# A change to a kernel

A Trainium2 kernel in raw Bass. Each change is traced through the code before it is run; then its result is given, and at the end why.

## The inputs

From the reference program:

~~~python
D_MODEL = 1024
BATCH = 1
SEQ = 512
DEPTH = 1
DEC_BATCH = 8
DEC_SEQ = 8
PAST_LEN = 256
PAGE_SIZE = 128
N_HEADS = 8
N_KV = 2
GROUP = N_HEADS // N_KV
HEAD_DIM = 64
ATTN_W = N_HEADS * HEAD_DIM
KV_W = N_KV * HEAD_DIM
CMP_LEN = 32
CMP_STRIDE = 16
SEL_LEN = 64
N_SEL = 8
WINDOW = 512
Q_BLOCK = 128
FORCE_BONUS = 1000.0
CONV_CH = D_MODEL // 2
CONV_WIDTH = 31
D_FF = 2816
FFN_CONV_WIDTH = 3
IN_W = ATTN_W + 6 * KV_W + 3 * N_HEADS + 2 * CONV_CH + 2 * D_MODEL
EPS = 1e-6
NEG = -1e30
TINY = 1e-30
kernel_name = "nsa_conformer_gated_hybrid_step"
~~~

The reference program's inputs, by name, type and shape:

~~~text
x_prompt: float32 [1, 512, 1024]
x_sample: float32 [8, 8, 1024]
cache_kv: float32 [1, 20, 128, 4, 2, 64]
state_kv_win: float32 [1, 8, 256, 2, 2, 64]
state_conv: float32 [1, 8, 30, 512]
state_ffn: float32 [1, 8, 2, 5632]
page_table: int32 [8, 2]
norm_mix_pre: float32 [1, 1024]
norm_mix_post: float32 [1, 1024]
norm_ffn_pre: float32 [1, 1024]
norm_ffn_post: float32 [1, 1024]
w_in: float32 [1, 1024, 4376]
w_phi_k: float32 [1, 2048, 64]
b_phi_k: float32 [1, 64]
w_phi_v: float32 [1, 2048, 64]
b_phi_v: float32 [1, 64]
w_attn_out: float32 [1, 512, 1024]
conv_w: float32 [1, 31, 512]
conv_b: float32 [1, 512]
conv_ln_g: float32 [1, 512]
conv_ln_b: float32 [1, 512]
w_conv_out: float32 [1, 512, 1024]
w_out: float32 [1, 1024, 1024]
w_up: float32 [1, 1024, 5632]
ffn_conv_w: float32 [1, 3, 5632]
ffn_conv_b: float32 [1, 5632]
w_down: float32 [1, 2816, 1024]
~~~

## The kernel

This version passes the check below. Parts that the changes do not touch are left out, as marked.

~~~python
from contextlib import ExitStack
import concourse.bass as bass
from concourse import mybir
F32 = mybir.dt.float32
F32R = mybir.dt.float32r
BF16 = mybir.dt.bfloat16
I32 = mybir.dt.int32
ALU = mybir.AluOpType
ACT = mybir.ActivationFunctionType
AX = mybir.AxisListType
P = 128
D = 1024
KT = D // P
SEQ = 512
DB, DT = 8, 8
NS = DB * DT
NT = SEQ + NS
TT = 5
HALF = NT // 2
PAST = 256
PAGE = 128
NPG = DB * PAST // PAGE
HEADS, KVH, G, HD = 8, 2, 4, 64
CL, CS = 32, 16
NCP = (SEQ - CL) // CS + 1
NCS = (PAST + DT - CL) // CS + 1
CC_T = SEQ + DB * PAST
NCALL = (CC_T - CL) // CS + 1
CH = 512
CT = CH // P
CW = 31
HIST = CW - 1
SB_S = HIST + DT
EXT = HIST + SEQ + DB * SB_S
FF = 2816
FT = FF // P
FW = 3
UEXT = 2 + SEQ + DB * (2 + DT)
CEXT = UEXT - 2
EPS = 1e-6
NEG = -1e30
TINY = 1e-30
OFF_KV = 512
OFF_GATE = OFF_KV + 6 * 128
OFF_GLU = OFF_GATE + 24
OFF_MRG = OFF_GLU + 2 * CH
IN_W = OFF_MRG + 2 * D
ROWS = [P] * 4 + [NS]
P_FW = 0
P_CW = P_FW + FW * 2 * FT
P_FB = P_CW + CW * CT
P_CB = P_FB + 2 * FT
P_GPRE = P_CB + CT
P_GFFN = P_GPRE + KT
P_LNG = P_GFFN + KT
P_LNB = P_LNG + CT
P_ALL = P_LNB + CT
S_GLU = 0
S_KV = S_GLU + 2 * CT
S_Q = S_KV + 6
S_GATE = S_Q + 4
S_G1 = S_GATE + 1
S_G0 = S_G1 + KT
S_MRG = S_G0 + KT
S_OUT = S_MRG + KT
S_UP = S_OUT + KT
S_DOWN = S_UP + 2 * FT
S_END = S_DOWN + FT
KV_SLOT = (2, 3, 0, 4, 1, 5)
S_CMP_K = S_KV + 1
S_CST = S_KV + 4
S_TOK = S_Q
S_GTOK = S_G1 + 1
S_GSEL = S_G1 + 3
S_VC = S_G1 + 5
LN_MEAN, LN_XC, LN_SQ, LN_VAR, LN_TAKE = (13, 29), (14, 30), (15, 31), (45, 47), (46, 48)
SEQ_GROUPS = [(0, 3), (3, 3), (6, 2)]
AHEAD = 1
def slot_dmas(s):
    if S_Q <= s < S_GATE:
        return 2
    if S_MRG <= s < S_OUT:
        return 3
    return 1
def raw_value(s):
    return 16 * sum(slot_dmas(x) for x in range(s % 2, s + 1, 2))
UNITS = [(4 + hf, 0, g, c) for hf in range(2) for c in (0, 1, 2) for g in range(KVH)]
UNITS += [(i, r, g, c) for i in (3, 2, 1, 0) for r in range(G) for c in (1, 2) for g in range(KVH)]
NU = len(UNITS)
NPAIR = NU // 2
LAST = [max(n for n, u in enumerate(UNITS) if u[0] == q) for q in range(6)]
LN_ADD = (4, 6, 8, 36, 38, 40)
LN_ROOT, LN_NORM, LN_SWISH = NU, NU, NU + 6
FIRST = [min(n for n, u in enumerate(UNITS) if u[0] == q) for q in range(6)]
def taps_by(s, s0):
    done = sum(3 if t < S_G1 else 2 for t in range(s0, s))
    return CW * done // (3 * (S_G1 - s0) + 2 * KT)
def place(q):
    return 5 - q if q < 4 else q - 4
FILL = [(2, 2)] * 6 + [(1, 1)] * 16 + [(2, 1), (2, 1), (2, 0)] * 2 + [(2, 2)] * 10 + [(4, 4), (2, 2), (2, 2)]
def fill_at(p, place):
    x = sum(a + b for a, b in FILL[:p])
    return (x, x + FILL[p][0]) if place == 0 else (x + FILL[p][0], x + sum(FILL[p]))
FILL_END = [min(p for p in range(len(FILL)) if fill_at(p, 1)[1] >= 8 * (j + 1)) for j in range(2 * KT)]
assert sum(a + b for a, b in FILL) == 16 * KT and len(FILL) == NPAIR + 3
assert all(fill_at(p, 1)[1] == 8 * (j + 1) for j, p in enumerate(FILL_END))
def width(n):
    q, _, _, c = UNITS[n]
    return (q + 1) * P if q < 4 else (DB * NCS if c == 0 else PAST + NS)
def build_layer(nc, x_prompt, x_sample, cache_kv, state_kv_win, state_conv, state_ffn, page_table,
# ... lines 111 to 116 left out
    with ctx:
        base = (nc.sbuf_base + 63) // 32 * 32
        def at(name, shape, dt, col):
            return nc.alloc_sbuf_tensor_at(name, shape, dt, offset=base + 4 * col)
        A = 0
        B = A + 2 * KT * NT
        C = B + 6 * 1024
        DD = C + 4 * NT
        E = DD + 6 * NT
        FV = E + TT * 768
        GK = FV + NPG * P
        H = GK + 2 * DB * PAST
        I = H + NPG * P
        J = I + 4096 + 2 * CC_T + 2 * 768
        K = J + CT * EXT + CT * NT + 8
# ... lines 132 to 138 left out
        qT = at("qT", [P, G, NT], F32, C)
# ... lines 140 to 161 left out
        sc = at("sc", [P, HEADS, NCP], F32, I + 9728)
# ... lines 163 to 201 left out
        used = [K]
        def small(name, shape, dt=F32):
            cols = 1
            for d in shape[1:]:
                cols *= d
            if dt == BF16:
                cols = (cols + 1) // 2
            t = at(name, shape, dt, used[0])
            used[0] += (cols + 7) // 8 * 8
            return t
# ... lines 212 to 218 left out
        rsel = small("rsel", [P, G])
        cneg = small("cneg", [P, 4, NCP])
        c01 = small("c01", [P, 4, NCP])
        mean_w = small("mean_w", [P, P])
        par = small("par", [P, P_ALL])
        bphi = small("bphi", [P, 2])
        ss = small("ss", [P, TT])
        ssh = small("ssh", [P, 2, TT])
        rstd = small("rstd", [P, TT])
        nmax = small("nmax", [P, NU])
        esum = small("esum", [P, NU])
        rinv = small("rinv", [P, NU])
        gtok = small("gtok", [P, TT, 24])
        gsel4 = small("gsel4", [P, 2, 6, G])
        gsel = small("gsel", [P, 2, 6])
        kcmp = small("kcmp", [P, NCP + DB * NCS])
        vcmpT = small("vcmpT", [P, NCP + DB * NCS])
        vcp = small("vcp", [NCP, P])
        vcs = small("vcs", [DB * NCS, P])
        qs = small("qs", [P, 2, P])
        cmax = small("cmax", [P, HEADS])
        csum = small("csum", [P, HEADS])
        cgate = small("cgate", [P, HEADS])
        ptab = small("ptab", [1, NPG], I32)
        pT3 = at("pT3", [P, 512], F32, used[0])
        sfT = small("sfT", [P, 2 * FT, 2 * DB])
        pT_at = [pT[:, 0, :], pT[:, 1, :], pT[:, 2, :], pT3[:, :]]
        assert base + 4 * used[0] <= nc.sbuf_usable_end, (base + 4 * used[0], nc.sbuf_usable_end)
        ps = ctx.enter_context(nc.psum_tensor("ps", [P, 8, 512], F32))
        pf = ps[:, :, :].rearrange("p b n -> p (b n)")
        LO = 512 - HALF
        def pair(q, a=0, b=NT, m=P):
            return pf[0:m, 1024 * q + LO + a:1024 * q + LO + b]
        def sem(name):
            return ctx.enter_context(nc.semaphore(name))
        raw_in = [sem("raw_in0"), sem("raw_in1")]
        hi_done = sem("hi_done")
        lo_done = sem("lo_done")
        slot_used = sem("slot_used")
        par_in = sem("par_in")
        scv_in = sem("scv_in")
        x_in = [sem(f"x_in{i}") for i in range(TT)]
        ptab_in = sem("ptab_in")
        bphi_in = sem("bphi_in")
        page_in = [sem("page_in0"), sem("page_in1")]
        phi_in = sem("phi_in")
        pool_init = sem("pool_init")
        const_ok = sem("const_ok")
        par_t = sem("par_t")
        par_ok = sem("par_ok")
# ... lines 269 to 288 left out
        kv_ok = sem("kv_ok")
        cc_ok = sem("cc_ok")
        q_ok = sem("q_ok")
        gt_ok = sem("gt_ok")
        mid_t = sem("mid_t")
        gtok_ok = sem("gtok_ok")
        g1_ok = sem("g1_ok")
        g0_full = sem("g0_full")
        g0_ev = sem("g0_ev")
        ktok_t = sem("ktok_t")
        ktok_ok = sem("ktok_ok")
        cst_t = sem("cst_t")
        cst_ok = sem("cst_ok")
        cst_out = sem("cst_out")
        kv_out = sem("kv_out")
        win_out = sem("win_out")
        cmp_mm = sem("cmp_mm")
        cmp_ok = sem("cmp_ok")
        vc_t = sem("vc_t")
        vc_ok = sem("vc_ok")
        rsel_ok = sem("rsel_ok")
        gsel_mm = sem("gsel_mm")
        gsel_ok = sem("gsel_ok")
        qs_ok = sem("qs_ok")
        s_full = sem("s_full")
        nmax_ok = sem("nmax_ok")
        exp_ok = sem("exp_ok")
        rinv_ok = sem("rinv_ok")
        scaled = sem("scaled")
        pt_full = sem("pt_full")
        pt_part = sem("pt_part")
        pt_ok = sem("pt_ok")
        pt_odd = sem("pt_odd")
        pt_half = sem("pt_half")
        pv_done = sem("pv_done")
        cs_half = sem("cs_half")
        cs_full = sem("cs_full")
        cs_step = sem("cs_step")
        ce_in = sem("ce_in")
        ce_ok = sem("ce_ok")
        pc_ok = sem("pc_ok")
        pct_full = sem("pct_full")
        pct_ok = sem("pct_ok")
        oh_ok = sem("oh_ok")
        ol_ok = sem("ol_ok")
        ln_mean = sem("ln_mean")
        ln_sum = sem("ln_sum")
        ln_xc = sem("ln_xc")
        ln_sq = sem("ln_sq")
        ln_var = sem("ln_var")
        ln_step = sem("ln_step")
        ln_rs = sem("ln_rs")
        ln_xn = sem("ln_xn")
        silu_ok = sem("silu_ok")
# ... lines 343 to 409 left out
        def out_w(st):
            if st < 2:
                b = (S_OUT + st) % 2
                return wh[:, b, :], wl[:, b, :]
            if st < 4:
                return wo1[:, st - 2, 0, :], wo1[:, st - 2, 1, :]
            if st < 6:
                return wo2[:, st - 4, 0, :], wo2[:, st - 4, 1, :]
            return wo3[:, st - 6, :], wo3[:, 2, :] if st == 6 else wo4[:, :]
        def out_ps(i):
            q = 1024 * (i if i < 4 else 2)
            return pf[0:ROWS[i], q:q + D]
        def z2_ps(i):
            q = 1024 * (0, 1, 3, 1, 3)[i]
            return pf[:, q:q + KT * ROWS[i]].rearrange("p (k t) -> p k t", t=ROWS[i])
        def z2_piece(n):
            i, a, b, h, c0 = ((0, 0, P, 0, 0), (1, 0, P, 0, P), (2, 0, 32, 0, 2 * P), (2, 32, P, 1, 0),
                              (3, 0, P, 1, 96), (4, 0, NS, 1, 96 + P))[n]
            return i, z2_ps(i)[:, :, a:b], z2[:, h, 0, :, c0:c0 + b - a], z2[:, h, 1, :, c0:c0 + b - a]
        def tap(c, l, part):
            w = par[:, P_CW + l * CT + c:P_CW + l * CT + c + 1]
            if part == 0:
                return w, ext[:, c, l:l + SEQ], yc[:, c, 0:SEQ]
            return (w, ext[:, c, HIST + SEQ:EXT].rearrange("p (b t) -> p b t", t=SB_S)[:, :, l:l + DT],
                    yc[:, c, SEQ:NT].rearrange("p (b t) -> p b t", t=DT))
# ... lines 435 to 440 left out
            def ring_free(s):
                sp.wait_ge(hi_done, s - 1)
                sp.wait_ge(lo_done, s - 1)
            def col_tile(s, v, c0, n=P):
                if s >= 2:
                    ring_free(s)
                dst = rawk[:, s % 2] if n == P else raw[:, s % 2, 0:KT * n].rearrange("p (k n) -> p k n", n=n)
                sp.dma_start(dst, v[:, :, c0:c0 + n]).then_inc(raw_in[s % 2], 16)
# ... lines 449 to 497 left out
        def _(pool):
            pool.sem_inc(h_mul, AHEAD)
            pool.dma_start(ptab[:, :], page_table.rearrange("b j -> (b j)").unsqueeze(0)).then_inc(ptab_in, 16)
            init = [0]
            def fill(t, v):
                pool.wait_ge(pool_init, init[0])
                nc.gpsimd.memset(t, v).then_inc(pool_init, 1)
                init[0] += 1
            def select(t, op, fillv, b0, pattern, cm):
                pool.wait_ge(pool_init, init[0])
                nc.gpsimd.affine_select(out=t, in_=t, compare_op=op, fill=fillv, base=b0, pattern=pattern,
                                        channel_multiplier=cm).then_inc(pool_init, 1)
                init[0] += 1
            fill(ident[:, :], 0.0)
            select(ident[:, :], ALU.not_equal, 1.0, 0, [[-1, P]], 1)
            pool.wait_ge(pool_init, init[0])
            nc.gpsimd.tensor_copy(identb[:, :], ident[:, :]).then_inc(const_ok, 1)
            pool.wait_ge(ptab_in, 16)
            def load_page(n):
                if n >= 2:
                    pool.wait_ge(past_t, n - 1)
                    pool.wait_ge(vcopy, 2 * (n - 1))
                pg = pool.value_load(ptab[0:1, n:n + 1], min_val=0, max_val=cache_kv.shape[1] - 1)
                pool.dma_start(page[:, n % 2, 0:512], cache_v[bass.ds(pg, 1)].rearrange("a t n -> (a t) n"))\
                    .then_inc(page_in[n % 2], 16)
                pool.dma_start(page[:, n % 2, 512:768], swin_v[n]).then_inc(page_in[n % 2], 16)
            load_page(0)
            load_page(1)
            fill(causal[:, :], 0.0)
            select(causal[:, :], ALU.is_ge, NEG, 0, [[-1, P]], 1)
            fill(rowsel[:, :, :], 1.0)
            for g in range(KVH):
                select(rowsel[g * HD:(g + 1) * HD, :, :].rearrange("k h p -> k (h p)"), ALU.is_equal, 0.0, 0,
                       [[-DT, DB], [0, G], [-1, DT]], 1)
            fill(newmask[:, :], 0.0)
            for g in range(KVH):
                rows = slice(g * HD, (g + 1) * HD)
                select(newmask[rows, :], ALU.is_ge, NEG, 0, [[-1, NS]], 1)
                select(newmask[rows, :], ALU.is_ge, NEG, DT - 1, [[DT, DB], [0, DT]], -1)
            fill(cmpmask[:, :], 0.0)
            for g in range(KVH):
                rows = slice(g * HD, (g + 1) * HD)
                select(cmpmask[rows, :], ALU.is_ge, NEG, 0, [[-DT, DB], [0, NCS]], 1)
                select(cmpmask[rows, :], ALU.is_ge, NEG, DT - 1, [[DT, DB], [0, NCS]], -1)
            fill(rselT[:, :], 1.0)
            select(rselT[:, :], ALU.is_equal, 0.0, 0, [[0, 4], [-1, G], [0, DT]], 1)
            fill(cneg[:, :, :], 0.0)
            select(cneg[:, :, :], ALU.is_ge, NEG, 1 - CL, [[P, 4], [-CS, NCP]], 1)
            fill(c01[:, :, :], 1.0)
            select(c01[:, :, :], ALU.is_ge, 0.0, 1 - CL, [[P, 4], [-CS, NCP]], 1)
            fill(phi[:, :, :], 0.0)
            pool.wait_ge(pool_init, init[0])
            nc.gpsimd.memset(mean_w[:, :], 1.0 / CH).then_inc(const_ok, 1)
            def load_phi(w):
                for g in range(KVH):
                    pool.dma_start(phi[g * HD:(g + 1) * HD, :, g * HD:(g + 1) * HD],
                                   w[0].rearrange("(l h) e -> h l e", h=HD)).then_inc(phi_in, 16)
            load_phi(w_phi_k)
            for g in range(KVH):
                for q, b in enumerate((b_phi_k, b_phi_v)):
                    pool.dma_start(bphi[g * HD:(g + 1) * HD, q:q + 1], b[0].unsqueeze(1)).then_inc(bphi_in, 16)
            for n in range(NPG):
                pool.wait_ge(page_in[n % 2], 32 * (n // 2 + 1))
                nc.gpsimd.tensor_copy(vsel[:, n, :], page[:, n % 2, 384:512]).then_inc(vcopy, 1)
                nc.gpsimd.tensor_copy(vwin[:, n, :], page[:, n % 2, 640:768]).then_inc(vcopy, 1)
                if n + 2 < NPG:
                    load_page(n + 2)
            pool.dma_start(wins_v[:, 0:PAST, :], state_kv_win[0].rearrange("b t a g h -> b t (a g h)"))\
                .then_inc(win_out, 16)
            for j in range(2):
# ... lines 568 to 572 left out
            for l in range(1, CW):
                pool.wait_ge(conv_prod, 2 * (l + 1))
                if l > 1:
                    pool.wait_ge(conv_3, l - 1)
                nc.gpsimd.tensor_tensor(yc[:, CT - 1, :], yc[:, CT - 1, :], cprod[:, l % 3, :], ALU.add)\
                    .then_inc(conv_3, 1)
            pool.wait_ge(gsel_ok, 1)
            for n, (q, r, g, c) in enumerate(UNITS):
# ... lines 581 to 585 left out
                if n in LN_ADD:
# ... lines 587 to 597 left out
                    nc.gpsimd.tensor_tensor(lnv[:, :], src[:, 0, :] if j % 3 == 0 else lnv[:, :], src[:, j % 3 + 1, :],
                                            ALU.add).then_inc(ln_sum, 1)
            pool.wait_ge(c_step, 2 * CT)
            pool.wait_ge(m_attn, 1)
# ... lines 602 to 636 left out
        def _(act):
# ... lines 638 to 648 left out
            def hi(s):
                act.wait_ge(raw_in[s % 2], raw_value(s))
                if s >= 2:
                    act.wait_ge(slot_used, s - 1)
                n = KT * 24 if s == S_GATE else 1024
                nc.scalar.copy(wh[:, s % 2, 0:n], raw[:, s % 2, 0:n]).then_inc(hi_done, 1)
            for t in range(TT + 1):
                if t < TT:
# ... lines 657 to 667 left out
            hi(0)
            hi(1)
            act.wait_ge(par_ok, 2)
            act.wait_ge(sq_done, TT)
            for k in range(KT):
                act.wait_ge(z_full, k + 1)
                nc.scalar.activation(zh[:, k, :], pf[:, 1024 * (k % 4):1024 * (k % 4) + NT], ACT.Copy,
                                     scale=par[:, P_GPRE + k:P_GPRE + k + 1]).then_inc(zhi_ok, 1)
            def cmp_bias(j):
                dst = (kcmp, vcmpT)[j]
                act.wait_ge(cmp_mm, j + 1)
                bk = 4
                nc.scalar.activation(dst[:, 0:NCP], ps[:, bk, 0:NCP], ACT.Identity, bias=bphi[:, j:j + 1])\
                    .then_inc(cmp_ok, 1)
                nc.scalar.activation(
                    dst[:, NCP:].rearrange("p (b n) -> p b n", n=NCS),
                    ps[:, bk, SEQ // CS:SEQ // CS + DB * PAST // CS].rearrange("p (b n) -> p b n", b=DB)[:, :, 0:NCS],
                    ACT.Identity, bias=bphi[:, j:j + 1]).then_inc(cmp_ok, 1)
            def state_rows_out():
                act.wait_ge(vcopy, 2 * NPG)
                act.wait_ge(cst_t, 1)
                nc.scalar.copy(cst[96:96 + HIST, 2, :], ps[0:HIST, 5, :]).then_inc(cst_ok, 1)
                for q, (_, nb) in enumerate(SEQ_GROUPS):
                    act.wait_ge(cst_t, q + 2)
                    nc.scalar.copy(cst[0:nb * SB_S, q, :], ps[0:nb * SB_S, (6, 7, 4)[q], :]).then_inc(cst_ok, 1)
                act.wait_ge(cst_ok, 4)
                act.dma_start(conv_prompt[0, 0], cst[96:96 + HIST, 2, :]).then_inc(cst_out, 16)
                for b in range(DB):
                    r0 = (b % 3) * SB_S + DT
                    act.dma_start(conv_sample[0, b], cst[r0:r0 + HIST, b // 3, :]).then_inc(cst_out, 16)
            def kv_rows(i):
                act.wait_ge(ktok_t, i + 1)
                b0 = (6 if i < 4 else 4) * 512
                nc.scalar.copy(ktok[0:ROWS[i], i, :], pf[0:ROWS[i], b0:b0 + 768]).then_inc(ktok_ok, 1)
            def kv_rows_out(i):
                act.wait_ge(ktok_ok, i + 1)
                act.dma_start(kvp_v[i * P:(i + 1) * P, :], ktok[:, i, 0:512]).then_inc(kv_out, 16)
                act.dma_start(winp_v[i * P:(i + 1) * P, :], ktok[:, i, 512:768]).then_inc(kv_out, 16)
# ... lines 706 to 722 left out
            def cmp_exp(i):
                act.wait_ge(ce_in, i + 1)
                if i >= 1:
                    act.wait_ge(pc_ok, i)
                nc.scalar.activation(se[:, :, :], sc[:, :, :], ACT.Exp).then_inc(ce_ok, 1)
            for s in range(S_G0):
                act.wait_ge(slot_used, s + 1)
# ... lines 730 to 737 left out
                elif s < S_Q:
                    nc.scalar.copy(kvT[:, KV_SLOT[s - S_KV], :], pair(e % 2)).then_inc(kv_ok, 1)
                elif s < S_GATE:
                    nc.scalar.mul(qT[:, s - S_Q, :], pair(e % 2), HD ** -0.5).then_inc(q_ok, 1)
                elif s == S_GATE:
                    nc.scalar.activation(gT[:, :], pair(e % 2, m=24), ACT.Sigmoid).then_inc(gt_ok, 1)
# ... lines 744 to 762 left out
                if s == S_GATE:
                    act.wait_ge(q_ok, G)
                    nc.scalar.copy(qs[:, :, :].rearrange("p h (b r t) -> p (h b) r t", r=G, t=DT),
                                   qT[:, :, SEQ:NT].rearrange("p r (b t) -> p b r t", t=DT)).then_inc(qs_ok, 1)
                if s == S_GTOK:
                    act.wait_ge(mid_t, 1)
                    nc.scalar.copy(gtok[:, 0:4, :], ps[:, 5, 0:96].rearrange("p (i c) -> p i c", c=24))\
                        .then_inc(gtok_ok, 1)
                    nc.scalar.copy(gtok[0:NS, 4, :], ps[0:NS, 5, 96:120]).then_inc(gtok_ok, 1)
                if s == S_VC:
                    act.wait_ge(vc_t, 1)
                    nc.scalar.copy(vcp[:, :], ps[0:NCP, 6, 256:256 + P]).then_inc(vc_ok, 1)
                    nc.scalar.copy(vcs[:, :], ps[0:DB * NCS, 6, 384:384 + P]).then_inc(vc_ok, 1)
            def gate_out(j):
                t = j // 2
# ... lines 778 to 785 left out
                else:
                    act.wait_ge(pv_done, LAST[5] + 1)
                nc.scalar.copy(g0_at[t][:, (j % 2) * HALF:(j % 2 + 1) * HALF], ps[:, 3, 0:HALF]).then_inc(g0_ev, 1)
            act.wait_ge(cst_out, 16 * (1 + DB))
            act.wait_ge(conv_3, CW - 1)
            for n in range(NU + 7):
                if n < NU:
# ... lines 793 to 795 left out
                    nc.scalar.activation(probs_at[n % 4][:, 0:width(n)], ps[:, n % 3, 0:width(n)], ACT.Exp,
                                         bias=nmax[:, n:n + 1], accum_out=esum[:, n:n + 1]).then_inc(exp_ok, 1)
                m = n - 4
                if 0 <= m < NU and m % 2:
# ... lines 800 to 803 left out
                    if q < 4:
                        nc.scalar.copy(pT_at[m % 4][:, 0:width(m)], ps[:, 4 + m % 2, 0:width(m)]).then_inc(pt_odd, 1)
                    elif c == 0:
                        nc.scalar.copy(pT_at[m % 4][0:DB * NCS, 0:P], ps[0:DB * NCS, 4 + m % 2, 0:P])\
                            .then_inc(pt_odd, 1)
                    else:
                        nc.scalar.copy(pT_at[m % 4][:, 0:PAST], ps[:, 4 + m % 2, 0:PAST]).then_inc(pt_half, 1)
                        nc.scalar.copy(pT_at[m % 4][0:NS, PAST:PAST + P], ps[0:NS, 4 + m % 2, PAST:PAST + P])\
                            .then_inc(pt_odd, 1)
# ... lines 813 to 855 left out
            def gate_0(m):
                if m >= 2:
                    act.wait_ge(m_sum, m - 1)
                nc.scalar.activation(ms[:, m % 2, 0, :], g0_at[m], ACT.Sigmoid).then_inc(m_sig, 1)
# ... lines 860 to 866 left out
            for st in range(2, 8):
                s = S_OUT + st
                act.wait_ge(raw_in[s % 2], raw_value(s))
                act.wait_ge(slot_used, S_MRG)
                nc.scalar.copy(out_w(st)[0], raw[:, s % 2, :]).then_inc(hi_done, 1)
            def square(i, half, s_end, junk_i, done):
                if half == 1 and i < TT - 1:
                    act.wait_ge(o_tile if s_end == S_UP else d_tile, i + 1)
                else:
                    act.wait_ge(slot_used, s_end)
                m = ROWS[i]
                nc.scalar.activation(junk_i[0:m], ps[0:m, (half * TT + i) % 8, :], ACT.Square,
                                     accum_out=ssh[0:m, half, i:i + 1]).then_inc(done, 1)
            def square_out(i):
                act.wait_ge(o_tile, i + 1)
                m = ROWS[i]
                nc.scalar.activation(hb[0:m, i, :], out_ps(i), ACT.Square, accum_out=ss[0:m, i:i + 1]).then_inc(o_sq, 1)
            def root_out(i):
                act.wait_ge(rs2_step, 2 * i + 2)
                m = ROWS[i]
                nc.scalar.activation(rstd[0:m, i:i + 1], ss[0:m, i:i + 1], ACT.Sqrt).then_inc(rs2, 1)
            def square_x1(i):
                act.wait_ge(x1_ok, i + 1)
                m = ROWS[i]
                nc.scalar.activation(hb[0:m, i, :], x1[0:m, i, :], ACT.Square,
                                     accum_out=ss[0:m, i:i + 1]).then_inc(sq3, 1)
            def root_x1(i):
                act.wait_ge(rs3_step, 2 * i + 2)
                m = ROWS[i]
                nc.scalar.activation(rstd[0:m, i:i + 1], ss[0:m, i:i + 1], ACT.Sqrt).then_inc(rs3, 1)
            def z2_high(n):
                i, src, high, _ = z2_piece(n)
                act.wait_ge(z2_full, i + 1)
                if n < 3:
                    act.wait_ge(slot_used, S_OUT + 4)
                else:
                    act.wait_ge(o_tile, TT)
                if n == 3:
                    act.wait_ge(z2_ok, 3)
                nc.scalar.copy(high, src).then_inc(z2_hi, 1)
            for t in range(6):
                if t < 3:
# ... lines 909 to 931 left out
            with act.Fori(0, FT) as i:
                for j in range(2):
                    b = (S_UP + j) % 2
                    act.wait_ge(raw_in[b], 16 * i + raw_value(S_UP + j + 2))
                    act.wait_ge(slot_used, 2 * i + (S_UP + j + 1))
                    nc.scalar.copy(wh[:, b, :], raw[:, b, :]).then_inc(hi_done, 1)
                    act.wait_ge(cv_step, 6 * i + AHEAD)
                    nc.scalar.copy(u[:, j, 2:2 + SEQ], pair(j, 0, SEQ)).then_inc(u_ev[j], 1)
                    nc.scalar.copy(u[:, j, 2 + SEQ:UEXT].rearrange("p (b t) -> p b t", t=DT + 2)[:, :, 2:DT + 2],
                                   pair(j, SEQ, NT).rearrange("p (b t) -> p b t", t=DT)).then_inc(u_ev[j], 1)
                act.wait_ge(cv_step, 6 * i + 3 + AHEAD)
                nc.scalar.activation(cv[:, 0, :], cv[:, 0, :], ACT.Gelu_apprx_tanh).then_inc(act_ok, 1)
            for kc in range(FT // 2):
                hi(S_DOWN + kc + 2)
                for q in range(2 * kc, min(2 * kc + 2, 11)):
                    act.wait_ge(ul_t, q + 1)
                    nc.scalar.copy(ustage[:, q * 512:(q + 1) * 512], ps[0:18, 5 + q % 3, :]).then_inc(ul_ev, 1)
            act.wait_ge(ffn_out, 32)
            act.wait_ge(gp2_in, 16)
            def root4(i):
                act.wait_ge(rs4_step, 2 * i + 2)
                m = ROWS[i]
                nc.scalar.activation(rstd[0:m, i:i + 1], ss[0:m, i:i + 1], ACT.Sqrt).then_inc(rs4, 1)
# ... lines 955 to 966 left out
        def _(dve):
            def lo(s):
                dve.wait_ge(hi_done, s + 1)
                n = KT * 24 if s == S_GATE else 1024
                nc.vector.tensor_tensor(wl[:, s % 2, 0:n], raw[:, s % 2, 0:n], wh[:, s % 2, 0:n].bitcast(F32),
                                        ALU.subtract).then_inc(lo_done, 1)
# ... lines 973 to 1005 left out
            def past(n):
                dve.wait_ge(past_t, n + 1)
                bk = 4 + n % 4
                a0 = (SEQ + n * P) // CS
                for j in range(2):
                    nc.vector.tensor_copy(cc[:, j, :, a0:a0 + P // CS],
                                          ps[:, bk, j * P:(j + 1) * P].rearrange("p (a s) -> p s a", s=CS))\
                        .then_inc(past_ev, 1)
                nc.vector.tensor_copy(kpast[:, :, n * P:(n + 1) * P],
                                      ps[:, bk, 256:512].rearrange("p (j t) -> p j t", j=2)).then_inc(past_ev, 1)
            def conv_taps(done, tiles, l0, l1):
                for l in range(l0, l1):
                    for part in range(2):
                        for n, c in enumerate(tiles):
                            w, src, dst = tap(c, l, part)
                            if l == 0:
                                if part == 0 and n == 0:
                                    dve.wait_ge(hist_ok, 2 * CT)
                                    dve.wait_ge(ext0, 1)
                                    dve.wait_ge(glu_p, tiles[-1] + 1)
                                    dve.wait_ge(glu_ok, tiles[-1] + 1)
                                nc.vector.tensor_scalar(dst, src, w, par[:, P_CB + c:P_CB + c + 1], ALU.mult,
                                                        ALU.add).then_inc(done, 1)
                            else:
                                dve.wait_ge(done, (2 * (l - 1) + part) * len(tiles) + n + 1)
                                nc.vector.scalar_tensor_tensor(dst, src, w, dst, ALU.mult, ALU.add)\
                                    .then_inc(done, 1)
            cstep = [0]
            def link(ins):
                cstep[0] += 1
                ins.then_inc(cs_step, 1)
                dve.wait_ge(cs_step, cstep[0])
            def cmp_soft(i):
                dve.wait_ge(cs_full, i + 1)
                link(nc.vector.tensor_tensor(
                    sc[:, :, :], ps[:, 7, 0:HEADS * 32].rearrange("p (h n) -> p h n", n=32)[:, :, 0:NCP],
                    cneg[:, 3 - i, :].unsqueeze(1).broadcast_to([P, HEADS, NCP]), ALU.add))
                link(nc.vector.tensor_reduce(cmax[:, :], sc[:, :, :], AX.X, ALU.max))
                nc.vector.tensor_tensor(sc[:, :, :], sc[:, :, :],
                                        cmax[:, :].unsqueeze(2).broadcast_to([P, HEADS, NCP]),
                                        ALU.subtract).then_inc(ce_in, 1)
            def cmp_norm(i):
                dve.wait_ge(ce_ok, i + 1)
                if i >= 1:
                    dve.wait_ge(pct_full, 2 * i)
                link(nc.vector.tensor_tensor(se[:, :, :], se[:, :, :],
                                             c01[:, 3 - i, :].unsqueeze(1).broadcast_to([P, HEADS, NCP]), ALU.mult))
                link(nc.vector.tensor_reduce(csum[:, :], se[:, :, :], AX.X, ALU.add))
                link(nc.vector.tensor_scalar(csum[:, :], csum[:, :], TINY, None, ALU.max))
                link(nc.vector.reciprocal(csum[:, :], csum[:, :]))
                link(nc.vector.tensor_tensor(cgate[:, :], csum[:, :], gtok[:, 3 - i, 0:HEADS], ALU.mult))
                nc.vector.tensor_tensor(sm[:, :, :], se[:, :, :],
                                        cgate[:, :].unsqueeze(2).broadcast_to([P, HEADS, NCP]),
                                        ALU.mult).then_inc(pc_ok, 1)
            def cmp_turn(i, hf):
                dve.wait_ge(pct_full, 2 * i + hf + 1)
                if i >= 2:
                    dve.wait_ge(pv_done, LAST[3 - (i - 2)] + 1)
                nc.vector.tensor_copy(pcT[:, i % 2, 4 * hf:4 * hf + 4, :].rearrange("p h t -> p (h t)"),
                                      ps[0:NCP, 7, :]).then_inc(pct_ok, 1)
            for s in range(S_G0):
                if s < S_G0 - 1:
# ... lines 1068 to 1087 left out
                if s == S_GSEL:
# ... lines 1089 to 1091 left out
                    for hf in range(2):
                        nc.vector.tensor_tensor(
                            gsel4[:, hf], ps[:, 5, 128 + 32 * hf:128 + 32 * hf + 24].rearrange("p (c r) -> p c r", r=G),
                            rsel[:, :].unsqueeze(1).broadcast_to([P, 6, G]), ALU.mult).then_inc(rsel_ok, 1)
                    dve.wait_ge(rsel_ok, 3)
                    nc.vector.tensor_reduce(gsel[:, :, :].rearrange("p h c -> p (h c)"),
# ... lines 1098 to 1203 left out
            def gained(i, half, sq, out, gain, done):
                dve.wait_ge(sq, half * TT + i + 1)
                m = ROWS[i]
                cols = slice(half * 512, (half + 1) * 512)
                nc.vector.tensor_tensor(out[0:m, i, cols], ps[0:m, (half * TT + i) % 8, :], gain[0:m, cols],
                                        ALU.mult).then_inc(done, 1)
            def first_half(sq, pre):
                dve.wait_ge(sq, TT)
                nc.vector.tensor_scalar(ssh[:, 0, 0:4], ssh[:, 0, 0:4], 1.0 / D, EPS, ALU.mult, ALU.add)\
                    .then_inc(pre, 1)
                nc.vector.tensor_scalar(ssh[0:NS, 0, 4:5], ssh[0:NS, 0, 4:5], 1.0 / D, EPS, ALU.mult, ALU.add)\
                    .then_inc(pre, 1)
            def mean_square(i, sq, pre, step):
                m = ROWS[i]
                dve.wait_ge(sq, TT + i + 1)
                dve.wait_ge(pre, 2)
                nc.vector.scalar_tensor_tensor(ss[0:m, i:i + 1], ssh[0:m, 1, i:i + 1], 1.0 / D, ssh[0:m, 0, i:i + 1],
                                               ALU.mult, ALU.add).then_inc(step, 1)
                dve.wait_ge(step, 2 * i + 1)
                nc.vector.reciprocal(ss[0:m, i:i + 1], ss[0:m, i:i + 1]).then_inc(step, 1)
            def add_normed(i, src, rs, ev, ok):
                m = ROWS[i]
                dve.wait_ge(rs, i + 1)
                dve.wait_ge(ev, TT + i + 1)
                nc.vector.scalar_tensor_tensor(x1[0:m, i, :], src[0:m, i, :], rstd[0:m, i:i + 1], x1[0:m, i, :],
                                               ALU.mult, ALU.add).then_inc(ok, 1)
            def scaled_out(i):
                dve.wait_ge(o_sq, i + 1)
                m = ROWS[i]
                nc.vector.tensor_scalar(ss[0:m, i:i + 1], ss[0:m, i:i + 1], 1.0 / D, EPS, ALU.mult, ALU.add)\
                    .then_inc(rs2_step, 1)
                dve.wait_ge(rs2_step, 2 * i + 1)
                nc.vector.reciprocal(ss[0:m, i:i + 1], ss[0:m, i:i + 1]).then_inc(rs2_step, 1)
                nc.vector.tensor_tensor(hb[0:m, i, :], out_ps(i), gpost[0:m, :], ALU.mult).then_inc(o_ev, 1)
            def add_out(i):
                dve.wait_ge(rs2, i + 1)
                dve.wait_ge(o_ev, i + 1)
                m = ROWS[i]
                nc.vector.scalar_tensor_tensor(x1[0:m, i, :], hb[0:m, i, :], rstd[0:m, i:i + 1], x1[0:m, i, :],
                                               ALU.mult, ALU.add).then_inc(x1_ok, 1)
            def mean_x1(i):
                dve.wait_ge(sq3, i + 1)
                m = ROWS[i]
                nc.vector.tensor_scalar(ss[0:m, i:i + 1], ss[0:m, i:i + 1], 1.0 / D, EPS, ALU.mult, ALU.add)\
                    .then_inc(rs3_step, 1)
                dve.wait_ge(rs3_step, 2 * i + 1)
                nc.vector.reciprocal(ss[0:m, i:i + 1], ss[0:m, i:i + 1]).then_inc(rs3_step, 1)
            def norm_x1(i):
                dve.wait_ge(rs3, i + 1)
                m = ROWS[i]
                nc.vector.scalar_tensor_tensor(hb[0:m, i, :], x1[0:m, i, :], rstd[0:m, i:i + 1], gffn[0:m, :],
                                               ALU.mult, ALU.mult).then_inc(xn2, 1)
            def z2_low(n):
                _, src, high, low = z2_piece(n)
                dve.wait_ge(z2_hi, n + 1)
                nc.vector.tensor_tensor(low, src, high.bitcast(F32), ALU.subtract).then_inc(z2_ok, 1)
# ... lines 1260 to 1291 left out
            with dve.Fori(0, FT) as i:
                for j in range(2):
# ... lines 1294 to 1312 left out
                    nc.vector.tensor_scalar(cv[:, j, :], u[:, j, 0:CEXT], par[:, bass.ds(t + P_FW, 1)],
                                            par[:, bass.ds(t + P_FB, 1)], ALU.mult, ALU.add).then_inc(cv_step, 1)
                    for l in (1, 2):
                        dve.wait_ge(cv_step, 6 * i + 3 * j + l + AHEAD)
                        nc.vector.scalar_tensor_tensor(cv[:, j, :], u[:, j, l:l + CEXT],
                                                       par[:, bass.ds(t + P_FW + l * 2 * FT, 1)],
                                                       cv[:, j, :], ALU.mult, ALU.add).then_inc(cv_step, 1)
                dve.wait_ge(h_mul, 2 * i + 2 + AHEAD)
                nc.vector.tensor_scalar(hh[:, bass.ds(i, 1), :], hs[:, :].unsqueeze(1), 1.0, None, ALU.mult)\
# ... lines 1322 to 1341 left out
        def _(pe):
            def three(out, a, b, start, stop):
                (ah, al), (bh, bl) = a, b
                nc.tensor.matmul(out, ah, bh, start=start, stop=False)
                nc.tensor.matmul(out, ah, bl, start=False, stop=False)
                return nc.tensor.matmul(out, al, bh, start=False, stop=stop)
            def tile(q, slot, k0, kn, src, m=P, view=None, halves=(0, 1)):
# ... lines 1349 to 1360 left out
                return last
            pe.wait_ge(const_ok, 1)
            pe.wait_ge(par_in, 16 * 9)
            nc.tensor.transpose(ps[:, 6, 0:P], par_raw[:, 0, :], ident[:, :])
# ... lines 1365 to 1367 left out
            def turn_x(src, full, taken):
                for k in range(KT):
                    if k == 3:
                        pe.wait_ge(par_ok, 2)
                    if k >= 4:
                        pe.wait_ge(taken, k - 3)
                    for i in range(TT):
                        c0 = 1024 * (k % 4) + i * P
                        mm = nc.tensor.transpose(pf[:, c0:c0 + ROWS[i]], src[0:ROWS[i], i, k * P:(k + 1) * P],
                                                 ident[0:ROWS[i], 0:ROWS[i]])
                    mm.then_inc(full, 1)
                pe.wait_ge(taken, KT)
# ... lines 1380 to 1387 left out
            def past(n):
                pe.wait_ge(page_in[n % 2], 32 * (n // 2 + 1))
                if n == 0:
                    pe.wait_ge(hist_ok, 2 * CT)
                    pe.wait_ge(par_ok, 2)
                if n >= 4:
                    pe.wait_ge(past_ev, 3 * (n - 3))
                for j, c0 in enumerate((0, 128, 256, 512)):
                    mm = nc.tensor.transpose(ps[:, 4 + n % 4, j * P:(j + 1) * P], page[:, n % 2, c0:c0 + P],
                                             ident[:, :])
                mm.then_inc(past_t, 1)
# ... lines 1399 to 1411 left out
            def state_rows():
                for c in range(CT):
                    mm = nc.tensor.transpose(ps[0:HIST, 5, c * P:(c + 1) * P], ext[:, c, SEQ:SEQ + HIST], ident[:, :])
                mm.then_inc(cst_t, 1)
                for q, (b0, nb) in enumerate(SEQ_GROUPS):
                    if q == 2:
                        pe.wait_ge(cmp_ok, 2)
                    for c in range(CT):
                        c0 = HIST + SEQ + b0 * SB_S
                        mm = nc.tensor.transpose(ps[0:nb * SB_S, (6, 7, 4)[q], c * P:(c + 1) * P],
                                                 ext[:, c, c0:c0 + nb * SB_S], ident[:, :])
                    mm.then_inc(cst_t, 1)
            def kv_rows(i):
                if i == 0:
                    pe.wait_ge(kv_ok, 6)
                    pe.wait_ge(cst_ok, 4)
                elif i < 4:
                    pe.wait_ge(ktok_ok, i)
                else:
                    pe.wait_ge(cmp_ok, 4)
                for j in range(6):
                    c0 = (6 if i < 4 else 4) * 512 + j * P
                    mm = nc.tensor.transpose(pf[0:ROWS[i], c0:c0 + P], kvT[:, KV_SLOT[j], i * P:i * P + ROWS[i]], ident[:, :])
                mm.then_inc(ktok_t, 1)
            def cmp_scores(i):
                q0 = (3 - i) * P
                if i == 0:
                    pe.wait_ge(cmp_ok, 4)
                else:
                    pe.wait_ge(pct_ok, 2 * i)
                if i in (1, 2):
                    pe.wait_ge(ln_xc, CT * i)
                if i == 3:
                    pe.wait_ge(ln_step, 2)
                for h in range(HEADS):
                    g, r = h // G, h % G
                    if h == G:
                        pe.wait_ge(cs_half, i + 1)
                    mm = nc.tensor.matmul(ps[:, 7, h * 32:h * 32 + NCP], qT[g * HD:(g + 1) * HD, r, q0:q0 + P],
                                          kcmp[g * HD:(g + 1) * HD, 0:NCP], start=True, stop=True)
                    if h == G - 1:
                        mm.then_inc(cs_half, 1)
                mm.then_inc(cs_full, 1)
            z = (zh, zl)
            for s in range(S_G0):
                pe.wait_ge(lo_done, s + 1)
                if s >= 2:
                    t = s - 2
                    if t < S_KV and t % 2 == 0:
                        pe.wait_ge(sg_ok, t // 2 + 1)
                    elif t < S_KV:
                        pe.wait_ge(glu_p, t // 2 + 1)
                        pe.wait_ge(glu_ok, t // 2 + 1)
                    elif t < S_Q:
                        pe.wait_ge(kv_ok, t - S_KV + 1)
                    elif t < S_GATE:
                        pe.wait_ge(q_ok, t - S_Q + 1)
                    elif t == S_GATE:
                        pe.wait_ge(gt_ok, 1)
                    else:
# ... lines 1472 to 1498 left out
                if s == S_GSEL:
                    pe.wait_ge(const_ok, 2)
                    pe.wait_ge(gtok_ok, 2)
                    nc.tensor.transpose(ps[:, 5, 256:256 + G], rselT[:, :], ident[0:G, 0:G])
# ... lines 1503 to 1506 left out
                if s == S_VC:
                    pe.wait_ge(cmp_ok, 4)
                    nc.tensor.transpose(ps[0:NCP, 6, 256:256 + P], vcmpT[:, 0:NCP], ident[:, :])
                    nc.tensor.transpose(ps[0:DB * NCS, 6, 384:384 + P], vcmpT[:, NCP:], ident[:, :]).then_inc(vc_t, 1)
            def gate(x0, x1):
                for x in range(x0, x1):
# ... lines 1513 to 1523 left out
            def cmp_turn(i, hf):
                if hf == 0:
                    pe.wait_ge(pc_ok, i + 1)
                else:
                    pe.wait_ge(pct_ok, 2 * i + 1)
                for h in range(4):
                    mm = nc.tensor.transpose(ps[0:NCP, 7, h * P:(h + 1) * P], sm[:, 4 * hf + h, :], ident[:, :])
                mm.then_inc(pct_full, 1)
            def scores(p):
# ... lines 1533 to 1550 left out
                if c == 0:
                    for rows, bk in heads:
                        nc.tensor.matmul(ps[:, bk, 0:w], qs[rows, hf, :], kcmp[rows, NCP:], start=True, stop=False)
                    for rows, bk in heads:
                        nc.tensor.matmul(ps[:, bk, 0:w], rowsel[rows, hf, :], cmpmask[rows, :], start=False,
                                         stop=True).then_inc(s_full, 1)
                    return
                for b in range(4):
# ... lines 1559 to 1671 left out
            def attn_out(m):
                s = S_MRG + m
                pe.wait_ge(lo_done, s + 1)
                if m >= 2:
                    pe.wait_ge(m_mul, 2 * m - 2)
                tile(2 * (m % 2), s % 2, 0, CT, (oh, ol)).then_inc(m_attn, 1)
            def conv_out(m):
                s = S_MRG + m
                tile(2 * (m % 2) + 1, s % 2, CT, CT, (ch, cl_at)).then_inc(slot_used, 1)
# ... lines 1681 to 1711 left out
            pe.wait_ge(m_mul, 2 * KT - 2)
            def out_mm(i, kc, half, used=False):
                w = [v.rearrange("p (k n) -> p k n", n=512) for v in out_w(2 * kc + half)]
                for kk in range(2):
                    k = 2 * kc + kk
                    mm = three(out_ps(i)[:, half * 512:(half + 1) * 512],
                               (mh[:, k, i * P:i * P + ROWS[i]], ml[:, k, i * P:i * P + ROWS[i]]),
                               (w[0][:, kk, :], w[1][:, kk, :]), k == 0, k == KT - 1)
                    if used:
                        mm.then_inc(slot_used, 1)
                return mm
            def turn_z2(i):
                pe.wait_ge(xn2, i + 1)
                for k in range(KT):
                    mm = nc.tensor.transpose(z2_ps(i)[:, k, :], hb[0:ROWS[i], i, k * P:(k + 1) * P],
                                             ident[0:ROWS[i], 0:ROWS[i]])
                mm.then_inc(z2_full, 1)
# ... lines 1729 to 1777 left out
            def last_rows(half, kc):
                if half or kc > 5:
                    return
                pe.wait_ge(u_kept, 4 * FT)
                for q in range(2 * kc, min(2 * kc + 2, 11)):
                    if q >= 3:
                        pe.wait_ge(ul_ev, q - 2)
                    for t in range(4):
                        mm = nc.tensor.transpose(ps[0:18, 5 + q % 3, t * P:(t + 1) * P], ulast[:, 4 * q + t, :],
                                                 ident[:, :])
                    mm.then_inc(ul_t, 1)
# ... lines 1789 to 1791 left out
_INS = ["x_prompt", "x_sample", "cache_kv", "state_kv_win", "state_conv", "state_ffn", "page_table",
# ... lines 1793 to 1795 left out
_OUTS = [(1, SEQ, D), (DB, DT, D), (1, 1, SEQ, 4, KVH, HD), (1, DB, DT, 4, KVH, HD), (1, 1, SEQ, 2, KVH, HD),
         (1, DB, PAST + DT, 2, KVH, HD), (1, 1, HIST, CH), (1, DB, HIST, CH), (1, 1, FW - 1, 2 * FF),
         (1, DB, FW - 1, 2 * FF)]
def kernel(**inputs):
# ... lines 1800 to 1805 left out
    for name in _INS:
        a = _np.ascontiguousarray(inputs[name])
        arrays[f"in_{name}_dram"] = a
        args.append(nc.dram_tensor(f"in_{name}_dram", a.shape, _mybir.dt.from_np(a.dtype), kind="ExternalInput").ap())
    for i, shape in enumerate(_OUTS):
        args.append(nc.dram_tensor(f"out_{i}_dram", shape, _mybir.dt.float32, kind="ExternalOutput").ap())
# ... lines 1812 to 1815 left out
~~~

## The check

Each version is built for the chip and then run in the instruction-level simulator with its race detector on. The run must end, and the outputs must be finite and agree with the reference within bounds. A version can fail by a data race, a semaphore race, a deadlock, NaN or inf, wrong values, a read of memory that it has not written, or a refusal by the build. The simulator fills memory that was never written with NaN and refuses most reads of bytes that still belong to an earlier tile.

## Change 1, to the kernel above

~~~diff
--- before.py
+++ after.py
@@ -241,6 +241,7 @@
         cgate = small("cgate", [P, HEADS])
         ptab = small("ptab", [1, NPG], I32)
         pT3 = at("pT3", [P, 512], F32, used[0])
+        kblk = at("kblk", [P, KVH, 32], F32, used[0] + 512)
         sfT = small("sfT", [P, 2 * FT, 2 * DB])
         pT_at = [pT[:, 0, :], pT[:, 1, :], pT[:, 2, :], pT3[:, :]]
         assert base + 4 * used[0] <= nc.sbuf_usable_end, (base + 4 * used[0], nc.sbuf_usable_end)
@@ -304,6 +305,7 @@
         win_out = sem("win_out")
         cmp_mm = sem("cmp_mm")
         cmp_ok = sem("cmp_ok")
+        kblk_ok = sem("kblk_ok")
         vc_t = sem("vc_t")
         vc_ok = sem("vc_ok")
         rsel_ok = sem("rsel_ok")
@@ -321,7 +323,6 @@
         pt_odd = sem("pt_odd")
         pt_half = sem("pt_half")
         pv_done = sem("pv_done")
-        cs_half = sem("cs_half")
         cs_full = sem("cs_full")
         cs_step = sem("cs_step")
         ce_in = sem("ce_in")
@@ -546,6 +547,7 @@
             fill(c01[:, :, :], 1.0)
             select(c01[:, :, :], ALU.is_ge, 0.0, 1 - CL, [[P, 4], [-CS, NCP]], 1)
             fill(phi[:, :, :], 0.0)
+            fill(kblk[:, :, :], 0.0)
             pool.wait_ge(pool_init, init[0])
             nc.gpsimd.memset(mean_w[:, :], 1.0 / CH).then_inc(const_ok, 1)
             def load_phi(w):
@@ -683,6 +685,12 @@
                     dst[:, NCP:].rearrange("p (b n) -> p b n", n=NCS),
                     ps[:, bk, SEQ // CS:SEQ // CS + DB * PAST // CS].rearrange("p (b n) -> p b n", b=DB)[:, :, 0:NCS],
                     ACT.Identity, bias=bphi[:, j:j + 1]).then_inc(cmp_ok, 1)
+                if j == 0:
+                    act.wait_ge(const_ok, 2)
+                    act.wait_ge(cmp_ok, 2)
+                    for g in range(KVH):
+                        rows = slice(g * HD, (g + 1) * HD)
+                        nc.scalar.copy(kblk[rows, g, 0:NCP], kcmp[rows, 0:NCP]).then_inc(kblk_ok, 1)
             def state_rows_out():
                 act.wait_ge(vcopy, 2 * NPG)
                 act.wait_ge(cst_t, 1)
@@ -1038,8 +1046,9 @@
             def cmp_soft(i):
                 dve.wait_ge(cs_full, i + 1)
                 link(nc.vector.tensor_tensor(
-                    sc[:, :, :], ps[:, 7, 0:HEADS * 32].rearrange("p (h n) -> p h n", n=32)[:, :, 0:NCP],
-                    cneg[:, 3 - i, :].unsqueeze(1).broadcast_to([P, HEADS, NCP]), ALU.add))
+                    sc[:, :, :].rearrange("p (g r) n -> p g r n", g=KVH),
+                    ps[:, 7, 0:HEADS * 32].rearrange("p (r g n) -> p g r n", r=G, n=32)[:, :, :, 0:NCP],
+                    cneg[:, 3 - i, :].unsqueeze(1).unsqueeze(1).broadcast_to([P, KVH, G, NCP]), ALU.add))
                 link(nc.vector.tensor_reduce(cmax[:, :], sc[:, :, :], AX.X, ALU.max))
                 nc.vector.tensor_tensor(sc[:, :, :], sc[:, :, :],
                                         cmax[:, :].unsqueeze(2).broadcast_to([P, HEADS, NCP]),
@@ -1443,14 +1452,10 @@
                     pe.wait_ge(ln_xc, CT * i)
                 if i == 3:
                     pe.wait_ge(ln_step, 2)
-                for h in range(HEADS):
-                    g, r = h // G, h % G
-                    if h == G:
-                        pe.wait_ge(cs_half, i + 1)
-                    mm = nc.tensor.matmul(ps[:, 7, h * 32:h * 32 + NCP], qT[g * HD:(g + 1) * HD, r, q0:q0 + P],
-                                          kcmp[g * HD:(g + 1) * HD, 0:NCP], start=True, stop=True)
-                    if h == G - 1:
-                        mm.then_inc(cs_half, 1)
+                pe.wait_ge(kblk_ok, 2)
+                for r in range(G):
+                    mm = nc.tensor.matmul(ps[:, 7, r * 64:(r + 1) * 64], qT[:, r, q0:q0 + P],
+                                          kblk[:, :, :].rearrange("p g n -> p (g n)"), start=True, stop=True)
                 mm.then_inc(cs_full, 1)
             z = (zh, zl)
             for s in range(S_G0):
~~~

### Trace

1. Hunks in order.
- Allocation: `kblk` `[P, KVH, 32]` F32 at `used[0] + 512`, between `pT3` and `sfT`.
- Semaphores: `kblk_ok` is added and `cs_half` removed.
- Pool: `fill(kblk[:, :, :], 0.0)` after the `phi` fill.
- ACT `cmp_bias(0)`: waits on `const_ok` 2 and `cmp_ok` 2, then two copies from `kcmp` into `kblk`.
- DVE `cmp_soft`: the first add reads bank 7 in (r g n) order and writes `sc` as g, r, n.
- PE `cmp_scores`: four K=128 matmuls of 64 columns replace eight K=64 matmuls of 31 columns, and a wait on `kblk_ok` 2 replaces the one on `cs_half`.

2. Placement. `kblk` spans 2·32 = 64 columns, from used+512 to used+576. `pT3` spans used+0 to used+512, so the two are adjacent and do not overlap. `at` does not advance `used[0]`, so `sfT = small(...)` begins at used+0. It has 44·16 = 704 columns and covers all of `kblk`. The end of the allocation is still used+704, so the asserted total does not change.

3. Can an `sfT` write land on live `kblk` bytes? `sfT` also covers `pT3`, which is `pT_at[3]`. NU is 12 + 64 = 76, so unit 75 (75 % 4 = 3) uses `pT3`, at the very end of attention. A whole-tensor write of `sfT` must follow that. The last `kblk` read is in `cmp_scores(3)`. Its result goes through `pct_ok`, and the probability bank turned for tile 3−3 = 0 feeds tile 0's attention output. In UNITS the sequence (3, 2, 1, 0) puts tile 0 last. The writer of `sfT` is in left-out lines. Only a write of channel tiles 32 to 35 alone, made ahead of the rest, could hurt, and no printed line shows one. This remains a small uncertainty.

4. Could `kblk` damage `sfT` instead? Its writes are the pool fill during setup and the two ACT copies in `cmp_bias(0)`, all before `cmp_scores(0)`. `sfT` content must be later than `pT3`, so nothing is clobbered.

5. Is the zero fill ordered before the ACT copies? `fill` increments `pool_init` and `init[0]`. The next line is `pool.wait_ge(pool_init, init[0])`, which counts the new fill. Only then does the `mean_w` memset make the second `const_ok` increment. The first is the `identb` copy, and it cannot supply both counts. So `act.wait_ge(const_ok, 2)` means all 64 columns are zero on all partitions. That wait also covers different Q7 cores, since the semaphore reflects completion of the instruction.

6. Could that wait deadlock? Before `mean_w`, the pool waits on `ptab_in`, its own `pool_init`, and nothing from ACT. `load_page(0)` and `load_page(1)` skip the `n >= 2` waits. The pool therefore reaches count 2 unaided.

7. The ACT read after write. The first activation writes `kcmp[:, 0:31]` and the second writes the sample columns, each incrementing `cmp_ok`. At j = 0 the value reaches exactly 2, and j = 1's increments come later on the same queue. `act.wait_ge(cmp_ok, 2)` therefore closes the same-engine hazard. The copies use rows 0–63 into block 0 and rows 64–127 into block 1, with source and destination partitions alike. Both operands are SBUF F32, so they are legal for ScalarE.

8. What does `kblk` hold? Block 0 has keys on rows 0–63, with zeros on rows 64–127. Block 1 is the mirror. Column 31 of both is zero from the fill. There is no unwritten byte in the 64 columns read by the PE.

9. PE order. For i = 0 the PE waits on `cmp_ok` 4 and then `kblk_ok` 2. The two increments come only from the two copies, and ACT issues them before j = 1's activations. No cycle arises, because `cmp_bias(0)` needs only `cmp_mm` 1 and the pool. For i = 1, 2 and 3 the wait already holds.

10. Matmul arithmetic. At r = 0 and i = 0, `qT[:, 0, 384:512]` is `[128,128]` and the moving operand is `[128,64]`. The output is bank 7, columns 0:64. Columns 0:31 hold the sum over rows 0–63 of q·k for group 0, and the other half adds q·0. `qT` is finite and fully written: `nc.scalar.mul(qT[:, s - S_Q, :], pair(e % 2), ...)` covers all 128 partitions, and the old matmuls read both halves as well. At r = 3 the output is columns 192:256. Both operands are F32 at K = 128, M = 128, N = 64, within one bank.

11. Does `start=True` in four groups of one bank lose anything? By the Trainium skill's PSUM page, `first_mm` clears written-bits over the bank but not data, and each group here is a single matmul. The finished values of r = 0 stay when r = 1 starts.

12. What did `cs_half` protect? It separated head 3 (rows 0–63) from head 4 (rows 64–127), different row tiles writing bank 7. The Trainium skill's PSUM page says two such writes may collide. The new matmuls all use the whole row range, so no pair of different row tiles remains inside the function. No printed line still uses `cs_half`; `scores` is partly left out, but its name and visible body show no link to it.

13. Reuse of bank 7 across calls. The waits on `pct_ok` 2i, on `ln_xc` and on `ln_step` remain ahead of the first matmul. The footprint grows by column 255 and the gap columns, within the same bank, which the guards treat as a whole. The single `cs_full` increment is on the r = 3 matmul. MATMULs complete in program order, so DVE's `cs_full` i+1 covers all four.

14. The DVE view. `"p (r g n) -> p g r n"` with r = 4, n = 32 gives g = 2, with strides g 32, r 64, n 1, cut to 31. Check head 5 (g = 1, r = 1): it reads column 64 + 32 = 96, which is where r = 1, block 1 was written. `sc` splits to (2, 4, 31), so head 5 lands at sc row 5, the order that `gtok[:, 3 - i, 0:HEADS]` expects. `cneg` goes `[P,31]` → `[P,1,31]` → `[P,1,1,31]` and broadcasts to `[P,2,4,31]`. All three shapes agree.

15. Is that operand encodable? There are three free dimensions beside the partition, which matches the three 3-D patterns that the Trainium skill gives for this instruction. One input is in PSUM and one in SBUF, and the output is SBUF F32. This looks legal, with slight doubt about how the dimensions are counted.

16. Other pool counts: `init[0]` is generated, so the extra fill shifts every later pool wait with it. The semaphore total is unchanged by the one-for-one swap.

17. Weighing. No fault is found in order, values or shapes. The riskiest new access is the PE read of `kblk`, hand-placed under `sfT`. Its writers are closed by `pe.wait_ge(kblk_ok, 2)` and `act.wait_ge(const_ok, 2)`, and its lifetime ends before the `pT3` alias does. The unseen `sfT` writer is the residual risk. The forecast is that this version will pass.

Verdict before the run: it passes the check (chance of passing: 86 in 100).

### Result

The version passed the check. It also gave the right result on a Trainium2 chip.

## Why change 1 passed

A near version failed with a data race:

~~~text
PsumBankConflict: PSUM bank conflict (core 0): PE WRITE(ps) and the earlier Activation READ(ps) both use PSUM bank 4, partitions 0-31, and nothing orders them: the earlier instruction is Activation instruction #52 and engine PE is only synchronized with Activation instructions through #51.
Prior Instruction I-1290 : ACT Activation wait:S[const_ok]>=2 out=[dt.float32@kblk_155_set:[[64, 64], [1, 31]]] in=[dt.float32@ps_set+2048:[[4096, 64], [1, 31]], dt.float32@bphi_135_set:[[2, 64], [1, 1]], 1, 0] func=ActivationFunctionType.Identity  update:S[kblk_ok]++1
[cut]
~~~

From that version to this one:

~~~diff
--- before.py
+++ after.py
@@ -242,5 +242,5 @@
         ptab = small("ptab", [1, NPG], I32)
         pT3 = at("pT3", [P, 512], F32, used[0])
-        kblk = at("kblk", [P, KVH, 32], F32, used[0])
+        kblk = at("kblk", [P, KVH, 32], F32, used[0] + 512)
         sfT = small("sfT", [P, 2 * FT, 2 * DB])
         pT_at = [pT[:, 0, :], pT[:, 1, :], pT[:, 2, :], pT3[:, :]]
@@ -688,8 +688,8 @@
                 if j == 0:
                     act.wait_ge(const_ok, 2)
+                    act.wait_ge(cmp_ok, 2)
                     for g in range(KVH):
                         rows = slice(g * HD, (g + 1) * HD)
-                        nc.scalar.activation(kblk[rows, g, 0:NCP], ps[rows, 4, 0:NCP], ACT.Identity,
-                                             bias=bphi[rows, 0:1]).then_inc(kblk_ok, 1)
+                        nc.scalar.copy(kblk[rows, g, 0:NCP], kcmp[rows, 0:NCP]).then_inc(kblk_ok, 1)
             def state_rows_out():
                 act.wait_ge(vcopy, 2 * NPG)
~~~

The easy place to break is the end of `cmp_bias(0)`. There ACT fills `kblk` after its two `cmp_ok` increments, and those increments are what frees PSUM bank 4 for PE.

The printed `state_rows` shows the handshake: `pe.wait_ge(cmp_ok, 2)`, then transposes into bank 4 through `(6, 7, 4)[q]`. `cmp_bias(1)` also reads bank 4, so PE must refill it; that writer is left out.

The near version built `kblk` with `nc.scalar.activation(... ps[rows, 4, 0:NCP] ...)` and incremented only `kblk_ok`. Its message names that read: `in=` at `ps_set+2048`, 64 partitions, `kblk_ok` update, Activation #52. PE was synchronized only through #51, likely the second `cmp_ok` activation. Which PE write met it is not named.

This version has `nc.scalar.copy(kblk[rows, g, 0:NCP], kcmp[rows, 0:NCP])`. The source is SBUF, so the last bank 4 read for j = 0 is again the one that raises `cmp_ok` to 2. The new SBUF dependency is closed by `act.wait_ge(cmp_ok, 2)`, and PE's read of `kblk` by `pe.wait_ge(kblk_ok, 2)`.

The rule that two engines on one bank and quadrant must be ordered comes from the message and from the Trainium skill's PSUM page. The order itself comes from the code.

The trace in hindsight. The forecast was right. Step 7 came nearest to the cause: it noted that the copies have SBUF operands and that `act.wait_ge(cmp_ok, 2)` orders the `kcmp` read. It took this as operand legality and never asked who reuses bank 4 after `cmp_ok` 2, so the main risk went unexamined; step 13 followed bank 7 only. Steps 3 and 4 rested on left-out lines: the `sfT` writer and its time are not printed, and "must be later than `pT3`" is a guess. The result settles that doubt for this run, and the doubt in step 15 about the four-dimensional view in `cmp_soft`, which was built and ran correctly. The chip's right result is a separate observation from the simulator's pass.

To carry over. When a change adds a consumer after the increment that releases a PSUM bank, check whether it reads that bank or an SBUF copy. A read placed after the release needs a wait that covers it on the engine that reuses the bank.
